# A change to a kernel

A Trainium2 kernel in raw Bass. Each change is traced through the code before it is run; then its result is given, and at the end why.

## The inputs

From the reference program:

~~~python
D_MODEL = 1024
BATCH = 1
SEQ = 512
DEPTH = 2
N_MIXERS = 2
PLE_DIM = 256
CONV_DIM = D_MODEL
CONV_WIDTH = 31
HEAD_DIM = 64
HEADS_PER_GROUP = 8
DILATION_GROUPS = ((128, 1), (512, 4), (2048, 16))
N_GROUPS = len(DILATION_GROUPS)
QKV_DIM = N_GROUPS * HEADS_PER_GROUP * HEAD_DIM
ATTN_OUT_DIM = HEADS_PER_GROUP * HEAD_DIM
BLOCK = 128
ROPE_THETA = 500000.0
ROT_DIM = HEAD_DIM // 4
EPS = 1e-6
NEG_INF = -1e30
N_CONV_LAYERS = (DEPTH + 1) // 2
N_ATTN_LAYERS = DEPTH // 2
OUT_SCALE = (2.0 * DEPTH) ** -0.5
PLE_SCALE = 0.5
DEPTH_2 = 1
CHUNK = 64
ATT_HEADS = 8
ATT_KV_HEADS = 2
ATT_HEAD_DIM = 64
IDX_HEADS = 8
IDX_HEAD_DIM = 64
TOPK_MAX = 256
Q_BLOCK = 128
MLSTM_HEADS = 4
MLSTM_QK_DIM = 64
MLSTM_V_DIM = 128
CONV_WIDTH_2 = 4
MIX_A = ATT_HEADS * ATT_HEAD_DIM
MIX_B = MLSTM_HEADS * MLSTM_V_DIM
D_FF = 2816
D_IN = sum(SPLIT_WIDTHS)
_drawn_inputs = setup_inputs
def setup_inputs(seed=0):
    out = dict(first_inputs(seed))
    for name, value in second_inputs(seed + 1).items():
        if name != "x":
            out[name + "_2"] = value
    return out
def setup_inputs(seed=0):
    import zlib
    import numpy as np
    out = dict(_drawn_inputs(seed))
    spreads = {}
    factors = {'norm_g': 7.191,
     'conv_dw_b': 5.406,
     'conv_ln_g': 8.0,
     'conv_ln_b': 8.0,
     'attn_q_norm': 8.0,
     'attn_k_norm': 8.0,
     'ple_norm_g': 33.731,
     'ffn1_norm_2': 5.276,
     'mix_norm_2': 3.849,
     'q_norm_2': 94.389,
     'k_norm_2': 92.637,
     'idx_k_norm_2': 112.232,
     'conv_b_2': 28.871,
     'b_i_2': 200.0,
     'b_f_2': 39.472,
     'm_head_norm_2': 64.0,
     'ffn2_norm_2': 23.702}
    for name, (base, spread) in spreads.items():
        noise = np.random.default_rng([zlib.crc32(name.encode()), seed]).standard_normal(out[name].shape)
        drawn = base * np.exp(spread * noise) if base else spread * noise
        out[name] = __import__('jax').numpy.asarray(drawn.astype(out[name].dtype))
    for name, factor in factors.items():
        out[name] = (out[name] * factor).astype(out[name].dtype)
    return out
~~~

## The kernel

This version passes the check below. Parts that the changes do not touch are left out, as marked.

~~~python
from collections import defaultdict
from contextlib import ExitStack, contextmanager
import numpy as np
import concourse.bass as bass
from concourse import mybir
P = 128
S = 512
D = 1024
KC = D // P
RING = 4
AHEAD = 3
EPS = 1e-6
# ... lines 13 to 18 left out
GROUPS = 3
TOPK = 128
MH = 4
NQ = S // P
# ... lines 23 to 28 left out
PARAMS = {}
# ... lines 30 to 34 left out
    PARAMS[_name] = _at
    _at += _n
NPARAM = _at
# ... lines 38 to 54 left out
class Counts:
    def __init__(self):
        self.n, self.rate, self.i = defaultdict(int), {}, None
    def at(self, sem, off=0):
        v = self.n.get(sem, 0) + off
        if self.i is not None and self.rate.get(sem, 0):
            if v <= 0 and not isinstance(sem, str):
                raise ValueError(f"a wait in a loop against {v}: {sem.name}")
            return self.i * self.rate[sem] + v
        return v
    def up(self, sem, by=1):
        self.n[sem] = self.n.get(sem, 0) + by
        return self.at(sem)
    @contextmanager
    def repeat(self, eng, times, rates):
        before = dict(self.n)
# ... lines 71 to 76 left out
        if made != {s: r for s, r in rates.items() if r}:
            raise ValueError("rates: " + str({(s if isinstance(s, str) else s.name): r for s, r in made.items()}))
# ... lines 79 to 87 stand in the diff
             10: ("h", 2), 13: ("h", 3)}
MIX_TILES = (("v", 3), ("kv", 0), ("q", 0), ("o", 0), ("q", 1), ("q", 2), ("o", 1), ("q", 3), ("kv", 2), ("o", 2),
# ... lines 90 to 95 left out
FILL_NO = {u: n for n, u in enumerate(FILL)}
# ... lines 97 to 100 left out
def build(nc, weights, x_in, ple_in, pos_in, params_in, consts_in, masks_in, out, spill):
    ctx = ExitStack()
    with ctx:
        def sb(name, shape, dt=F32):
            return ctx.enter_context(nc.sbuf_tensor(name, shape, dt))
        def sem(name):
            return ctx.enter_context(nc.semaphore(name))
        X = sb("X", [P, KC, S])
        def scope(*specs):
            with ExitStack() as s:
                return [s.enter_context(nc.sbuf_tensor(n, sh, dt)) for n, sh, dt in specs]
# ... lines 112 to 119 left out
        par = sb("par", [P, NPARAM])
        con = sb("con", [P, NCONST])
        sq = sb("sq", [P, 2, S])
        tmp = sb("tmp", [P, 2, S])
# ... lines 124 to 126 left out
        rx = sb("rx", [P, S])
        ps = ctx.enter_context(nc.psum_tensor("ps", [P, 8, S], F32))
# ... lines 129 to 135 left out
        with ExitStack() as s_first:
            ex, at_C, at_S = [s_first.enter_context(nc.sbuf_tensor(n, [P, S], F32)) for n in ("ex", "at_C", "at_S")]
            G_hi, G_lo, pl_P1 = scope(("G_hi", [P, KC, S], F32R), ("G_lo", [P, KC, S], F32R),
# ... lines 139 to 146 left out
            _, _, _, rp = scope(("rp_Y", [P, KC, S], F32), ("rp_G", [P, KC, S], F32), ("rp_raw", [P, 4, S], F32),
                                ("rp", [P, 5, S], F32))
            (at_raw, at_pair, at_mask, at_T, at_SG, at_Sm, at_PT, at_st, at_Yh, at_Yl, at_V) = scope(
                ("at_raw", [P, 12, S], F32), ("at_pair", [P, 2, S], F32), ("at_mask", [P, 4, 768], F32),
# ... lines 151 to 157 stand in the diff
            def keep(n, sh, dt):
                return s_mix.enter_context(nc.sbuf_tensor(n, sh, dt))
            N_hi, N_lo = keep("N_hi", [P, KC, S], F32R), keep("N_lo", [P, KC, S], F32R)
            IW = keep("IW", [P, NQ, 8], F32)
            ds_kvi = keep("ds_kvi", [P, 3, S], F32)
            ds_st, ds_mx = keep("ds_st", [P, 32, 4], F32), keep("ds_mx", [P, 8], F32)
            ds_U = X
            with ExitStack() as s_ml:
                ml_U, ml_k, ml_m, ml_h, ml_EB, ml_cT = [s_ml.enter_context(nc.sbuf_tensor(n, sh, F32)) for n, sh in (
                    ("ml_U", [P, 12, S]), ("ml_k", [HEAD, MH, S]), ("ml_m", [4, 2, S]), ("ml_h", [P, S]),
                    ("ml_EB", [P, S]), ("ml_cT", [P, NQ, 4]))]
                ml_sm, ml_g = scope(("ml_sm", [P, S], F32), ("ml_g", [4, 4, S], F32))
                ml_NM, ml_NMd, ml_E = scope(("ml_NM", [P, S], F32), ("ml_NMd", [P, NQ, P], F32),
# ... lines 171 to 181 left out
        tile_done = sem("tile_done")
        read_out = sem("read_out")
        ended = {e: sem(f"ended_{e}") for e in ("act", "dve", "pe", "pool")}
        act_chain = sem("act_chain")
        dve_chain = sem("dve_chain")
        gated = sem("gated")
        sq_done = sem("sq_done")
        sq_used = sem("sq_used")
# ... lines 190 to 195 left out
        var_done = sem("var_done")
# ... lines 197 to 217 left out
        v_turned = sem("v_turned")
        v_copied = sem("v_copied")
# ... lines 220 to 224 left out
        gates_in = sem("gates_in")
# ... lines 226 to 231 left out
        max_made = sem("max_made")
        max_copied = sem("max_copied")
# ... lines 234 to 237 left out
        sums_made = sem("sums_made")
        h_done = sem("h_done")
# ... lines 240 to 247 left out
                if v and s not in (tile_done, read_out, "prep", "tile") and s not in landed:
# ... lines 249 to 289 left out
        V0 = GROUPS * 4
        def attention_over(k, chunk=(), unit=()):
            for kind, sems in (("chunk", chunk), ("unit", unit)):
                for s in sems:
# ... lines 294 to 299 stand in the diff
            return t[:, bass.ds(j, 1), :]
        def flat(ap):
            return ap.rearrange("p a b -> p (a b)")
        @block.sync
        def _(sp):
# ... lines 305 to 308 left out
            sp.dma_start(par[:, PARAMS["w_mq"]:NPARAM], params_in[:, PARAMS["w_mq"]:NPARAM]).then_inc(late_loaded, 16)
# ... lines 310 to 322 left out
        def _(pool):
# ... lines 324 to 327 left out
        def _(act):
            k = Counts()
            k.up(x_summed)
            def link(instr):
                instr.then_inc(act_chain, 1)
                act.wait_ge(act_chain, k.up(act_chain))
            def copy(out_ap, in_ap):
                return act.activation(out_ap, in_ap, ACT.Copy)
            def prep():
                n = k.n.get("prep", 0)
                s = n % RING
                act.wait_ge(landed[s], k.up(landed[s], 16))
                if n >= RING:
                    act.wait_ge(tile_done, k.at("prep", 1 - RING))
                copy(w_hi[:, s, :], w_raw[:, s, :]).then_inc(hi_done, 1)
                k.up("prep")
            def prep_rates(tiles, **more):
                return {"prep": tiles, **{landed[s]: 4 * tiles for s in range(RING)}}
            def square(src):
                n = k.n.get(sq_done, 0)
                if n >= 2:
                    act.wait_ge(sq_used, k.at(sq_done, -1))
                act.activation(sq[:, n % 2, :], src, ACT.Square).then_inc(sq_done, 1)
                k.up(sq_done)
            def logs():
                act.preload_act_table_set("natural_log_exp_and_others")
            def guess(bank, scale, made=None, times=1):
# ... lines 355 to 359 left out
                act.activation(r0[:, :], r0[:, :], ACT.Exp, scale=-0.5).then_inc(r0_done, 1)
                k.up(r0_done)
            def guess_var():
                act.wait_ge(var_done, k.up(var_done))
                link(act.activation(r0[:, :], var[:, :], ACT.Ln))
                act.activation(r0[:, :], r0[:, :], ACT.Exp, scale=-0.5).then_inc(r0_done, 1)
                k.up(r0_done)
# ... lines 367 to 374 left out
            def new_x(m, n, hi, gain, made):
                act.wait_ge(made, k.up(made))
                if hi is not None:
                    for j in range(m, m + n):
                        act.activation(hi[:, j, :], X[:, j, :], ACT.Copy, scale=col(gain, j)).then_inc(split_hi, 1)
                        k.up(split_hi)
                square_x(m, n)
            def split(dst, src_slot=None, src=None):
                act.wait_ge(tmp_done, k.up(tmp_done))
                copy(dst, tmp[:, src_slot, :] if src is None else src).then_inc(split_hi, 1)
# ... lines 385 to 390 left out
            def ple(hi, gain):
# ... lines 392 to 394 left out
                for u in range(KC):
                    k.up(tile_done)
                    act.wait_ge(read_out, k.up(read_out))
                    act.activation(sq[:, u % 2, :], tmp[:, u % 2, :], ACT.Sigmoid).then_inc(gated, 1)
                    k.up(gated)
                    if u < KC - 1:
                        prep()
# ... lines 402 to 411 stand in the diff
                        act.dma_start(spill[:, u:u + 1, :], X[:, u:u + 1, :]).then_inc(x_kept, 16)
            def ffn_up():
                logs()
                guess(4, 1.0 / D)
                with k.repeat(act, FF // 2, {scaled: 2, tmp_done: 2, gated: 2, split_hi: 2, **prep_rates(4)}) as i:
                    for j in range(2):
# ... lines 418 to 423 left out
                        copy(chunk(mid_hi, 2 * i + j), tmp[:, j:j + 1, :]).then_inc(split_hi, 1)
                        k.up(split_hi)
            act.dma_start(par[:, 0:PARAMS["w_mq"]], params_in[:, 0:PARAMS["w_mq"]]).then_inc(par_loaded, 16)
# ... lines 427 to 431 left out
            for q in range(4):
                act.wait_ge(x_loaded[q], 16)
                if q >= 2:
                    act.wait_ge(sq_used, q - 1)
                act.activation((sq, tmp)[q % 2][:, :, :], X[:, 2 * q:2 * q + 2, :], ACT.Square).then_inc(sq_done, 1)
# ... lines 437 to 447 left out
            copy(pl_hi[:, :, :], pl_raw[:, :, :]).then_inc(act_out, 1)
            k.up(act_out)
            k.up(dve_out)
            for c in range(KC):
                act.wait_ge(tile_done, k.up(tile_done, 2))
# ... lines 453 to 464 left out
                copy(cv_yh[:, c % 2, PAD:PAD + S], cv_a[:, c % 2, :]).then_inc(y_hi, 1)
                k.up(y_hi)
                prep()
                act.wait_ge(tile_done, k.up(tile_done))
# ... lines 469 to 477 left out
            def projected(t):
                act.wait_ge(tile_done, k.up(tile_done))
                for q in range(2):
# ... lines 481 to 483 left out
                    copy(dst, src).then_inc(read_out, 1)
# ... lines 485 to 513 left out
                    projected(3)
                    act.dma_start(rp[:, 0, :].bitcast(I32), pos_in.to_broadcast([P, S])).then_inc(pos_loaded, 16)
# ... lines 516 to 522 stand in the diff
                    act.activation(at_C[:, :], rp[:, 4, :], ACT.Sin).then_inc(angles_used, 1)
            prep()
            adds_to_x(1, G_hi, "ple_g0", between=angles)
# ... lines 526 to 533 left out
            normed = k.n[n_done]
            for c in range(5):
                a = c - 1
                for j in range(SLOTS):
# ... lines 538 to 542 left out
                    for step in ((1, 2) if c == 4 else (2, 1)):
                        if a < 0 or not 0 <= j - step < UNITS:
                            continue
                        if step == 2:
                            act.wait_ge(t_done, UNITS * a + j - 1)
                            copy(at_PT[:, :], flat(ps[:, 4:6, :])[:, 0:768]).then_inc(pt_done, 1)
# ... lines 549 to 556 left out
                    if v is not None:
                        pair = c if j else a
                        act.wait_ge(v_turned, GROUPS * pair + v + 1)
                        copy(at_V[:, 3 * (pair % 2) + v, :], ps[:, 1, :]).then_inc(v_copied, 1)
                    if c < 4 and j - 1 in SUM_SLOT:
                        k.up(sq_used)
                        guess_var()
                    if j == 0 and a >= 1:
                        split(at_Yh[:, a - 1, :], 0)
                    if c < 4:
                        k.up(tile_done)
                        k.up(read_out)
                        if j == 9:
                            act.wait_ge(read_out, k.at(read_out))
# ... lines 571 to 577 stand in the diff
                            raw = at_raw[:, 6 * (c % 2) + QK_TILES.index(j), :]
# ... lines 579 to 584 stand in the diff
                                act.wait_ge(n_done, normed + n - 1)
                            for h in range(2):
# ... lines 587 to 601 stand in the diff
            stage_end(act, "act", k, 6)
            begin(k, 7)
# ... lines 604 to 607 left out
            adds_to_x(3, H_hi, "mix", keep=True)
# ... lines 609 to 627 left out
            for t in range(13):
# ... lines 629 to 632 left out
                if 0 <= t - 5 < MH:
# ... lines 634 to 636 left out
                    copy(ml_k[:, h, :], ps[0:HEAD, 7, :]).then_inc(qk_copied, 1)
                if 0 <= t - 2 < MH:
                    act.wait_ge(conv_done, t - 1)
                    act.activation(ml_U[:, t - 2, :], ml_h[:, :], ACT.Silu).then_inc(xc_done, 1)
                if t == 6:
                    act.wait_ge(gates_in, 1)
# ... lines 643 to 648 left out
                if t == 10:
                    act.wait_ge(small_turned, 2)
                    copy(ml_cT[:, :, :], ps[:, 4, 0:16].rearrange("p (b h) -> p b h", h=4)).then_inc(small_copied, 1)
                if t == 12:
                    act.wait_ge(v_turned, V0 + 1)
                    copy(ml_U[:, 4, :], ps[:, 5, :]).then_inc(v_copied, 1)
                if t > RAW_TILES:
                    prep()
                if t >= RAW_TILES:
# ... lines 658 to 661 left out
                    act.wait_ge(tile_done, k.up(tile_done))
                    copy(first_out(t), ps[:, bank_of(TILES0[9] + t), :]).then_inc(read_out, 1)
# ... lines 664 to 676 left out
            logs()
            for s_ in range(15):
# ... lines 679 to 698 stand in the diff
                        last = act.activation(ml_E[:, at.start:at.start + P], ml_NMd[:, b, :], ACT.Exp,
                                              bias=ml_cT[:, b, h:h + 1])
                        if b < NQ - 1:
                            last = act.activation(ml_E[:, at.start + P:at.stop], ml_NM[:, P * (b + 1):S], ACT.Exp,
                                                  bias=ml_cT[:, b, h:h + 1])
                        last.then_inc(decay_done, 1)
# ... lines 705 to 713 stand in the diff
                    act.activation(mix_out(s_), ps[:, (s_ + 1) % 2, :], ACT.Sigmoid if gate else ACT.Copy)\
                        .then_inc(read_out, 1)
# ... lines 716 to 718 left out
                if phase == 2 and h:
                    split(yb_hi[:, h - 1, :], 1)
                if HEAD_SUMS.get(s_ + 1, "h")[0] == "c":
                    act.wait_ge(read_out, k.at(read_out))
                    square(dsa_chunk(HEAD_SUMS[s_ + 1][1])[0])
# ... lines 724 to 730 left out
            for u in range(32):
# ... lines 732 to 735 left out
                copy(ds_PT[:, u % 2, 0:n], ps[:, 6 + u % 2, 0:n]).then_inc(pt_done, 1)
# ... lines 737 to 745 left out
                if u - 1 in FILL and FILL[u - 1][0] != "pb":
                    kind, n = FILL[u - 1]
                    act.wait_ge(tile_done, TILES0[10] + FILL_NO[u - 1] + 1)
                    copy(mb[:, n, :] if kind == "gb" else gate_a(n), ps[:, FILL_NO[u - 1] % 2, :]).then_inc(read_out, 1)
# ... lines 750 to 767 left out
            for m in range(4):
                prep()
                act.wait_ge(tmp_done, k.up(tmp_done))
                copy(m_hi[:, 2 * m:2 * m + 2, :], mb[:, 2 * m:2 * m + 2, :]).then_inc(split_hi, 1)
# ... lines 772 to 785 left out
        def _(dve):
            k = Counts()
            k.up(x_summed)
            def link(instr):
                instr.then_inc(dve_chain, 1)
                dve.wait_ge(dve_chain, k.up(dve_chain))
            def prep():
                n = k.n.get("prep", 0)
                s = n % RING
                dve.wait_ge(hi_done, k.up(hi_done))
                dve.tensor_tensor(w_lo[:, s, :], w_raw[:, s, :], w_hi[:, s, :].bitcast(F32), ALU.subtract)\
                    .then_inc(lo_done, 1)
                k.up("prep")
            def prep_rates(tiles):
                return {"prep": tiles, hi_done: tiles}
# ... lines 801 to 805 left out
            def refine(to):
                link(dve.tensor_tensor(to[:, :], r0[:, :], r0[:, :], ALU.mult))
                link(dve.scalar_tensor_tensor(to[:, :], to[:, :], -0.5, var[:, :], ALU.mult, ALU.mult))
                dve.scalar_tensor_tensor(to[:, :], to[:, :], 1.5, r0[:, :], ALU.add, ALU.mult).then_inc(rs_done, 1)
                dve.wait_ge(rs_done, k.up(rs_done))
            def head_var(bank):
                dve.wait_ge(sq_used, k.up(sq_used))
                dve.scalar_tensor_tensor(var[:, :], ps[:, bank, :], 1.0 / HEAD, ex[:, :], ALU.mult, ALU.add)\
                    .then_inc(var_done, 1)
                dve.wait_ge(var_done, k.up(var_done))
# ... lines 816 to 827 left out
            def split_x(m, n, hi, lo, gain):
                if hi is not None:
                    for j in range(m, m + n):
                        dve.wait_ge(split_hi, k.up(split_hi))
                        dve.scalar_tensor_tensor(lo[:, j, :], X[:, j, :], col(gain, j), hi[:, j, :].bitcast(F32),
                                                 ALU.mult, ALU.subtract).then_inc(split_lo, 1)
                        k.up(split_lo)
                sum_x(n)
# ... lines 836 to 843 left out
            def normed(gain, hi=H_hi, lo=H_lo, between=()):
                for c in range(KC + 1):
                    if c < KC:
                        if c >= 2:
                            dve.wait_ge(split_lo, k.at(split_lo))
                        dve.scalar_tensor_tensor(tmp[:, c % 2, :], X[:, c, :], col(gain, c), rx[:, :], ALU.mult,
                                                 ALU.mult).then_inc(tmp_done, 1)
                        k.up(tmp_done)
                    if c:
                        split(lo[:, c - 1, :], tmp[:, (c - 1) % 2, :], hi[:, c - 1, :])
                    if c in between:
                        between[c]()
            def ple(pl_P, hi, lo, gain):
# ... lines 857 to 859 left out
                for u in range(KC):
# ... lines 861 to 863 left out
                    dve.wait_ge(tile_done, k.up(tile_done))
                    dve.tensor_tensor(tmp[:, v, :], ps[:, bank_of(k.n["prep"] - AHEAD - 1), :], rx[:, :], ALU.mult)\
                        .then_inc(read_out, 1)
                    k.up(read_out)
                    if u:
                        split_x(u - 1, 1, hi, lo, gain)
                    dve.wait_ge(gated, k.up(gated))
                    link(dve.tensor_tensor(tmp[:, v, :], sq[:, v, :], pl_P[:, u, :], ALU.mult))
                    add_x(u, 1, tmp[:, v:v + 1, :], 1.0, x_new)
                split_x(KC - 1, 1, hi, lo, gain)
# ... lines 874 to 891 stand in the diff
                newton(4, 1.0 / D, rx)
                with k.repeat(dve, FF // 2, {scaled: 2, read_out: 2, tmp_done: 2, gated: 2, split_hi: 2, split_lo: 2,
                                             tile_done: 4, **prep_rates(4)}) as i:
                    for j in range(2):
                        prep()
                        dve.wait_ge(tile_done, k.up(tile_done))
                        dve.tensor_tensor(sq[:, j, :], ps[:, bank_of(k.n["prep"] - AHEAD - 1), :], rx[:, :],
# ... lines 899 to 901 left out
                        dve.wait_ge(tile_done, k.up(tile_done))
                        dve.tensor_tensor(tmp[:, j, :], ps[:, bank_of(k.n["prep"] - AHEAD - 1), :], rx[:, :],
                                          ALU.mult).then_inc(read_out, 1)
                        dve.wait_ge(read_out, k.up(read_out))
                        dve.wait_ge(gated, k.up(gated))
                        dve.tensor_tensor(tmp[:, j, :], sq[:, j, :], tmp[:, j, :], ALU.mult).then_inc(tmp_done, 1)
# ... lines 908 to 922 left out
            for c in range(KC):
# ... lines 924 to 953 left out
                dve.wait_ge(tile_done, TILES0[0] + CONV0[c + 1])
                dve.tensor_tensor(cv_Y[:, c, :], cv_acc[:, 0, :], ps[:, 5, :], ALU.add).then_inc(y_done, 1)
# ... lines 956 to 1030 left out
            for c in range(5):
                a = c - 1
                for j in range(SLOTS):
                    if c < 4 and j - 1 in SUM_SLOT:
                        head_var(1)
                    if a >= 0 and 0 <= j - 1 < UNITS:
# ... lines 1037 to 1041 left out
                        bank, probs = unit_home(a, u)
                        link(dve.tensor_tensor_reduce(
                            out=probs, in0=flat(ps[:, bank:bank + 2, :])[:, 0:768], in1=at_mask[:, u % 4, :],
                            scale=HEAD ** -0.5, scalar=TAKEN, op0=ALU.add, op1=ALU.max, accum_out=st[:, 0:1]))
                        dve.tensor_scalar(st[:, 1:2], st[:, 0:1], -1.0, None, ALU.mult).then_inc(m_done, 1)
                    if c < 4:
                        prep()
                        if c == 0 and j == 0:
                            newton(4, 1.0 / D, rx)
# ... lines 1051 to 1062 stand in the diff
                        dve.tensor_scalar(probs, probs, st[:, 3:4], None, ALU.mult).then_inc(p_done, 1)
                    if c < 4 and j - 1 in SUM_SLOT:
                        head_newton()
                        n = SUM_SLOT[j - 1]
                        raw, pair = at_raw[:, 6 * (c % 2) + n, :], at_pair[:, n % 2, :]
# ... lines 1068 to 1070 left out
                        link(dve.tensor_tensor(raw, raw, even, ALU.mult))
                        link(dve.tensor_tensor(raw, raw, pair, ALU.add))
                        dve.tensor_tensor(raw, raw, rs[:, :], ALU.mult).then_inc(n_done, 1)
# ... lines 1074 to 1077 left out
            attention_over(k, unit=(s_done, m_done, e_done, p_done, t_done, o_done))
            stage_end(dve, "dve", k, 4)
# ... lines 1080 to 1092 stand in the diff
            ple(pl_P1, H_hi, H_lo, "ffn1")
            stage_end(dve, "dve", k, 6)
# ... lines 1095 to 1098 left out
            adds_to_x(3, 0.5, H_hi, H_lo, "mix")
            stage_end(dve, "dve", k, 8)
            begin(k, 9)
            def first_raw(t):
                dve.wait_ge(tile_done, TILES0[9] + t + 1)
                dve.tensor_tensor(first_out(t), ps[:, bank_of(TILES0[9] + t), :], rx[:, :], ALU.mult)\
                    .then_inc(read_out, 1)
            prep()
# ... lines 1107 to 1113 stand in the diff
            def to_bias(acc):
                link(dve.tensor_scalar(acc, acc, TAKEN, -NEG, ALU.is_equal, ALU.mult))
                link(dve.tensor_scalar(acc, acc, NEG, None, ALU.add))
            def top_rounds(s_):
                b = TOP_ROUNDS[s_]
                acc = allowed(b)
                for _ in range(2):
# ... lines 1121 to 1154 left out
            for t in range(13):
                if t > RAW_TILES:
                    prep()
# ... lines 1158 to 1170 stand in the diff
                        dve.wait_ge(xc_done, h)
                    link(dve.tensor_scalar(ml_h[:, :], ml_U[:, h, :], col("conv2", 4 * h + 3), col("conv2_b", h),
                                           ALU.mult, ALU.add))
                    for tap in (1, 2, 3):
                        instr = dve.scalar_tensor_tensor(ml_h[:, tap:S], ml_U[:, h, 0:S - tap],
                                                         col("conv2", 4 * h + 3 - tap), ml_h[:, tap:S],
                                                         ALU.mult, ALU.add)
# ... lines 1178 to 1183 stand in the diff
                    link(dve.scalar_tensor_tensor(g[:, 1, :], g[:, 1, :], 0.0, ml_m[:, 0, :], ALU.min, ALU.subtract))
                    link(dve.memset(g[:, 3, :], 1.0))
                    link(dve.tensor_tensor_scan(g[:, 2, :], g[:, 3, :], g[:, 1, :], 0.0, ALU.mult, ALU.add))
# ... lines 1187 to 1190 left out
                if t == IDX_TILE + 2:
                    newton(4, 1.0 / HEAD, rs, sq_used)
                    dve.scalar_tensor_tensor(ds_kvi[:, 1, :], ds_kvi[:, 1, :], col("idx_norm"), rs[:, :], ALU.mult,
# ... lines 1194 to 1200 left out
            for s_ in range(15):
                h, phase = divmod(s_, 3)
                if s_ - 1 in HEAD_SUMS:
                    dve.wait_ge(sq_used, k.up(sq_used))
                    dve.tensor_scalar(var[:, :], ps[:, 7, :], 1.0 / (P if HEAD_SUMS[s_ - 1][0] == "h" else HEAD), EPS,
                                      ALU.mult, ALU.add).then_inc(var_done, 1)
                    dve.wait_ge(var_done, k.up(var_done))
# ... lines 1208 to 1210 left out
                if phase == 0 and h:
# ... lines 1212 to 1215 left out
                    dve.tensor_tensor(ml_h[:, :], ps[:, 2, :], tmp[:, 0, :], ALU.mult).then_inc(h_done, 1)
                    dve.wait_ge(h_done, h)
                if phase == 1 and h < MH:
                    dve.wait_ge(max_copied, h + 1)
# ... lines 1220 to 1254 left out
            def gate(u):
                m = FILL[u][1]
                dve.wait_ge(tile_done, TILES0[10] + FILL_NO[u] + 1)
# ... lines 1258 to 1290 left out
            for m in range(4):
                prep()
                dve.wait_ge(gated, k.up(gated))
                dve.wait_ge(tile_done, k.up(tile_done))
# ... lines 1295 to 1297 left out
                dve.tensor_tensor(y, y, g, ALU.add).then_inc(tmp_done, 1)
# ... lines 1299 to 1313 left out
        def _(pe):
            k = Counts()
            k.up(x_summed)
            def tile(groups, arriving=None, room=None):
# ... lines 1318 to 1320 left out
                for bank, first, last, blocks in groups:
                    if room is not None and bank in room:
                        pe.wait_ge(read_out, room[bank])
# ... lines 1324 to 1331 left out
                mm.then_inc(tile_done, 1)
            def two_tiles(banks, hi, lo, arriving, order, first_done=None):
# ... lines 1334 to 1336 left out
                for which, b in order:
# ... lines 1338 to 1345 left out
                    if b == KC - 1:
                        mm.then_inc(tile_done, 1)
# ... lines 1348 to 1351 left out
            def held_back(late, filling):
                first, second = [(0, b) for b in range(KC)], [(1, b) for b in range(KC)]
# ... lines 1354 to 1372 left out
            def norm(bank=4):
                pe.wait_ge(x_summed, k.at(x_summed))
                pe.matmul(ps[:, bank, :], ones, var[:, :], start=True, stop=True).then_inc(x_totalled, 1)
# ... lines 1376 to 1389 left out
            def down(first, last_pair):
                for m in range(KC):
                    pe.wait_ge(read_out, max(first if m // 2 % 2 == last_pair // 2 else first - 1, k.at(read_out, -3)))
# ... lines 1393 to 1398 left out
            def up():
                for u in range(2):
                    pe.wait_ge(read_out, k.at(read_out, -1))
                    tile([(bank_of(k.n["tile"]), True, True, blocks(H_hi, H_lo))], None if u else arrivals())
                    if u == 0:
                        norm()
                    tile([(bank_of(k.n["tile"]), True, True, blocks(H_hi, H_lo))])
                    k.up(read_out)
                with k.repeat(pe, FF // 2 - 1, {"tile": 4, lo_done: 4, read_out: 2}):
                    for u in range(2):
                        pair(H_hi, H_lo)
                k.up(split_lo, FF)
            begin(k, 0)
            pe.wait_ge(con_loaded, 16)
            for q in range(4):
# ... lines 1414 to 1416 left out
                mm.then_inc(sq_used, 1)
# ... lines 1418 to 1487 left out
            normed, gated_out = k.n[n_done], k.n[split_lo]
            def unit_scores(a, j):
# ... lines 1490 to 1492 left out
                if j == 0:
                    pe.wait_ge(n_done, normed + len(QK_TILES) * (a + 1))
                elif a < 3:
                    pe.wait_ge(m_done, UNITS * a + j)
                elif j == 1:
                    pe.wait_ge(read_out, k.at(read_out))
                    pe.wait_ge(v_copied, GROUPS * 4)
                    pe.wait_ge(var_done, 4 * len(QK_TILES))
                else:
                    pe.wait_ge(m_done, UNITS * a + j - 1)
                bank = unit_home(a, j)[0]
# ... lines 1504 to 1509 left out
            def unit_values(a, j):
                if 0 <= j - 2 < UNITS:
                    u = j - 2
                    rows, r = slice(HEAD * (u // 4), HEAD * (u // 4) + HEAD), u % 4
                    if u == 0:
                        pe.wait_ge(v_copied, GROUPS * (a + 1))
# ... lines 1516 to 1541 left out
            for c in range(5):
                a = c - 1
                for j in range(SLOTS):
# ... lines 1545 to 1547 left out
                    if c < 4:
                        first = c == 0 and j == 0
# ... lines 1550 to 1552 left out
                        if first:
# ... lines 1554 to 1559 left out
                        unit_values(a, j)
                    if 0 <= a < 3:
# ... lines 1562 to 1578 stand in the diff
            stage_end(pe, "pe", k, 4)
            begin(k, 5)
# ... lines 1581 to 1583 left out
            first_projection(1, (3,)).then_inc(tile_done, 1)
# ... lines 1585 to 1606 left out
            def turn_values(h, bank):
                pe.wait_ge(read_out, k.at(read_out, -1))
                if h:
                    pe.wait_ge(v_copied, V0 + h)
                for b in range(NQ):
                    mm = pe.transpose(ps[:, bank, b * P:(b + 1) * P], ml_U[:, 4 + h, b * P:(b + 1) * P], ident)
                mm.then_inc(v_turned, 1)
            for t in range(13):
# ... lines 1615 to 1618 left out
                elif t == RAW_TILES:
                    pe.wait_ge(read_out, max(READ0[9] - 3 + bank_of(k.n["tile"]), k.at(read_out, -2)))
# ... lines 1621 to 1654 left out
                if t >= 10:
                    b = t - 9
                    if t == 10:
                        pe.wait_ge(read_out, k.at(read_out, -1))
                        pe.wait_ge(n_done, k.up(n_done))
                        pe.wait_ge(qk_copied, MH)
                    for h in range(8):
# ... lines 1662 to 1664 left out
                        pe.matmul(ps[:, 6 + h % 2, 0:P * (b + 1)], ds_U[rows, 4 + h // 2, b * P:(b + 1) * P],
                                  ds_kvi[rows, 1, 0:P * (b + 1)], start=True, stop=True).then_inc(pe_out, 1)
# ... lines 1667 to 1669 left out
            def scores(u):
# ... lines 1671 to 1674 left out
                pe.matmul(ps[:, 4 + u % 2, 0:P * (b + 1)], ds_U[rows, c, b * P:(b + 1) * P],
                          ds_kvi[rows, 0, 0:P * (b + 1)], start=True, stop=True).then_inc(s_done, 1)
                k.up(s_done)
            for s_ in range(15):
                h, phase = divmod(s_, 3)
# ... lines 1680 to 1689 left out
                if phase == 0 and h < MH:
                    if h == 0:
                        pe.wait_ge(small_copied, 2)
                        pe.wait_ge(v_copied, V0 + 2)
# ... lines 1694 to 1699 left out
                    mm.then_inc(max_made, 1)
                if phase == 1 and h < MH:
                    pe.wait_ge(max_copied, h + 1)
                    pe.wait_ge(qk_copied, MH)
# ... lines 1704 to 1707 left out
                if phase == 2 and h < MH:
                    if h:
                        pe.wait_ge(h_done, h)
# ... lines 1711 to 1716 left out
                if s_ == 9:
                    pe.wait_ge(var_done, k.at(var_done))
# ... lines 1719 to 1721 left out
                    mm.then_inc(v_turned, 1)
                if s_ in HEAD_SUMS:
                    if s_ > min(HEAD_SUMS):
                        pe.wait_ge(var_done, k.at(var_done))
                    if s_ == 2:
                        pe.wait_ge(v_copied, V0 + MH)
                    if s_ == 10:
                        pe.wait_ge(v_copied, V0 + MH + 1)
# ... lines 1730 to 1748 left out
            pe.wait_ge(var_done, k.at(var_done))
# ... lines 1750 to 1826 left out
def _arrays(x, p, positions, norm_g, conv_w_in, conv_dw, conv_dw_b, conv_ln_g, conv_ln_b, conv_w_out, attn_w_in,
# ... lines 1828 to 1833 left out
    at = [0]
    def put(tiles):
        n, width = len(tiles), tiles.reshape(len(tiles), P, -1).shape[2]
        weights[at[0]:at[0] + n, :, :width] = tiles.reshape(n, P, width)
        at[0] += n
    def paired(a, b):
        return np.stack([_tiles(a), _tiles(b)], axis=1).reshape(-1, P, a.shape[0])
# ... lines 1841 to 1853 left out
    for c in range(KC):
        put(np.stack([t[s + c] for s in (0, KC, 2 * KC)]))
        for d in range(DIAG[c]):
            diag = np.zeros((1, P, 8, P), f)
            for n, tap in enumerate(PE_TAPS[c][8 * d:8 * d + 8]):
                diag[0, np.arange(P), n, np.arange(P)] = conv_dw[0][CONV_W - 1 - tap, P * c:P * (c + 1)]
            put(diag)
    put(wide(ple_w_proj[0]))
    put(wide(ple_w_proj[1]))
# ... lines 1863 to 1869 stand in the diff
    w = w_in_2[0]
    q, kk, v, iq, ik, iw, mx, mv, mi, mf, mo, ga, gb = np.split(
        w, np.cumsum([512, 128, 128, 512, 64, 8, 512, 512, 4, 4, 512, D]), axis=1)
# ... lines 1873 to 1875 left out
    parts = {"v": _tiles(mv), "o": _tiles(mo), "q": _tiles(q[:, heads]),
# ... lines 1877 to 1941 left out
~~~

## The check

Each version is built for the chip and then run in the instruction-level simulator with its race detector on. The run must end, and the outputs must be finite and agree with the reference within bounds. A version can fail by a data race, a semaphore race, a deadlock, NaN or inf, wrong values, a read of memory that it has not written, or a refusal by the build. The simulator fills memory that was never written with NaN and refuses most reads of bytes that still belong to an earlier tile.

## Change 1, to the kernel above

~~~diff
--- before.py
+++ after.py
@@ -79,9 +79,10 @@
         for s, r in made.items():
             self.n[s] = before.get(s, 0) + r * times
 SLOTS = 10
-QK_TILES = (0, 1, 3, 4, 6, 7)
+QK_TILES = (0, 1, 3, 4, 5, 6)
+V_TILES = (2, 7, 8)
 SUM_SLOT = {t + 1: n for n, t in enumerate(QK_TILES)}
-V_SLOT = {3 * g + 3: g for g in range(GROUPS)}
+V_SLOT = {t + 1: g for g, t in enumerate(V_TILES)}
 UNITS = 8
 IDX_TILE = 5
 HEAD_SUMS = {2: ("c", 0), 3: ("c", 2), 4: ("h", 0), 5: ("c", 3), 6: ("c", 4), 7: ("h", 1), 8: ("c", 5),
@@ -151,7 +152,6 @@
                 ("at_T", [P, 2, S], F32), ("at_SG", [P, 2, S], F32),
                 ("at_Sm", [P, 768], F32), ("at_PT", [P, 768], F32), ("at_st", [P, 4, 4], F32),
                 ("at_Yh", [P, 4, S], F32R), ("at_Yl", [P, 4, S], F32R), ("at_V", [P, 6, S], F32))
-            at_vT = tmp[:, 1, :]
         mid_hi, mid_lo = scope(("mid_hi", [P, FF, S], F32R), ("mid_lo", [P, FF, S], F32R))
         m_hi, m_lo = scope(("m_hi", [P, KC, S], F32R), ("m_lo", [P, KC, S], F32R))
         with ExitStack() as s_mix:
@@ -294,6 +294,8 @@
                     k.n[s] = k.n.get(s, 0) + TIMES[kind]
         def bank_of(tile):
             return tile % 4
+        def value_rows(c, g):
+            return at_SG[:, c % 2, :] if g == 1 else tmp[:, 1, :]
         def slot_bank(j):
             return 7 * (j % 2)
         def chunk(t, j):
@@ -402,10 +404,10 @@
                     new_x(u, 1, hi, gain, x_new)
             def adds_to_x(parts, hi, gain, squared=True, between=None, keep=False):
                 for u in range(KC):
+                    for _ in range(parts):
+                        prep()
                     if between is not None:
                         between(u)
-                    for _ in range(parts):
-                        prep()
                     if squared:
                         new_x(u, 1, hi, gain, read_out)
                     if keep:
@@ -516,7 +518,7 @@
             stage_end(act, "act", k, 1)
             begin(k, 2)
             def angles(u):
-                if u == 6:
+                if u == KC - 1:
                     act.wait_ge(angles_done, 2)
                     act.activation(at_S[:, :], at_C[:, :], ACT.Sin).then_inc(angles_used, 1)
                     act.wait_ge(angles_used, 1)
@@ -571,7 +573,7 @@
                             act.activation(at_SG[:, c % 2, :], at_SG[:, c % 2, :], ACT.Silu).then_inc(gated, 1)
                             k.up(gated)
                             logs()
-                        elif j % 3 == 2:
+                        elif j in V_TILES:
                             pass
                         else:
                             act.wait_ge(tile_done, k.at(tile_done))
@@ -579,6 +581,7 @@
                             copy(raw, ps[:, slot_bank(j), :]).then_inc(read_out, 1)
                             act.wait_ge(read_out, k.at(read_out))
                             n = len(QK_TILES) * c + QK_TILES.index(j)
+                            square(raw)
                             if n == 0:
                                 act.wait_ge(dve_out, k.at(dve_out))
                             if n >= 2:
@@ -587,15 +590,14 @@
                                 for to, of in ((0, 8), (8, 0)):
                                     act.dma_start(at_pair[h * HEAD + to:h * HEAD + to + 8, n % 2, :],
                                                   raw[h * HEAD + of:h * HEAD + of + 8, :])                                        .then_inc(pair_loaded[n % 2], 16)
-                            square(raw)
             split(at_Yh[:, 3, :], 0)
             attention_over(k, unit=(m_done, e_done, t_done, pt_done, o_done), chunk=(n_done,))
             stage_end(act, "act", k, 4)
             begin(k, 5)
             act.dma_start(pl_P1[:, :, :], spill).then_inc(restored, 16)
             for m in range(4):
+                new_x(2 * m, 2, G_hi, "ple_g1", read_out)
                 prep()
-                new_x(2 * m, 2, G_hi, "ple_g1", read_out)
             stage_end(act, "act", k, 5)
             begin(k, 6)
             ple(H_hi, "ffn1")
@@ -679,20 +681,24 @@
                 h, phase = divmod(s_, 3)
                 if s_ < len(MIX_TILES):
                     prep()
-                if s_ - 1 in HEAD_SUMS:
-                    k.up(sq_used)
-                    guess_var()
+                if s_ == 10:
+                    act.wait_ge(v_turned, V0 + MH + 1)
+                    copy(ds_kvi[:, 2, :], ps[:, 7, :]).then_inc(v_copied, 1)
                 if s_ < 3:
                     act.wait_ge(v_turned, V0 + s_ + 2)
                     copy(ml_U[:, 5 + s_, :], ps[:, 5 if s_ == 0 else 7, :]).then_inc(v_copied, 1)
-                if phase == 1 and h:
-                    act.wait_ge(h_done, h)
-                    square(ml_h[:, :])
                 if phase == 1 and h < MH:
                     act.wait_ge(max_made, h + 1)
                     copy(ml_NM[:, :], ps[:, 5, :])
                     act.activation(ml_EB[:, :], ps[:, 4, :], ACT.Exp).then_inc(max_copied, 1)
                     act.wait_ge(max_copied, h + 1)
+                if s_ - 1 in HEAD_SUMS:
+                    k.up(sq_used)
+                    guess_var()
+                if phase == 1 and h:
+                    act.wait_ge(h_done, h)
+                    square(ml_h[:, :])
+                if phase == 1 and h < MH:
                     act.wait_ge(diag_done, h + 1)
                     for b in range(NQ):
                         at = key_block(b)
@@ -705,9 +711,6 @@
                 if s_ == 14:
                     exps(0)
                     exps(1)
-                if s_ == 10:
-                    act.wait_ge(v_turned, V0 + MH + 1)
-                    copy(ds_kvi[:, 2, :], ps[:, 7, :]).then_inc(v_copied, 1)
                 if s_ < len(MIX_TILES):
                     act.wait_ge(tile_done, k.up(tile_done))
                     gate = MIX_TILES[s_][0] == "o"
@@ -874,18 +877,24 @@
             def adds_to_x(parts, scale, hi, lo, gain, squared=True, between=None, moved=()):
                 if squared:
                     link(dve.memset(var[:, :], 0.0))
-                for u in range(KC):
+                def aside(u):
                     for _ in range(parts):
                         prep()
                     if u and squared:
                         split_x(u - 1, 1, hi, lo, gain)
                     if between is not None:
                         between(u)
-                    dve.wait_ge(tile_done, k.up(tile_done, parts))
-                    bank = bank_of(k.n["prep"] - AHEAD - 1) if parts == 1 else u % 4
+                for u in range(KC):
+                    bank = bank_of(k.n["prep"] - AHEAD) if parts == 1 else u % 4
                     if u < len(moved):
                         bank += moved[u]
+                    first = parts == 1 and u < KC - 1
+                    if not first:
+                        aside(u)
+                    dve.wait_ge(tile_done, k.up(tile_done, parts))
                     add_x(u, 1, ps[:, bank:bank + 1, :], scale, read_out)
+                    if first:
+                        aside(u)
                 if squared:
                     split_x(KC - 1, 1, hi, lo, gain)
             def ffn_up():
@@ -1051,12 +1060,16 @@
                             link(dve.tensor_scalar(ex[:, :], var[:, :], EPS, None, ALU.mult))
                         k.up(tile_done)
                         k.up(read_out)
-                        if j == 9 or j % 3 == 2:
+                        if j == 9 or j in V_TILES:
                             dve.wait_ge(tile_done, k.at(tile_done))
                         if j == 9:
+                            dve.wait_ge(v_turned, GROUPS * c + 2)
                             dve.tensor_tensor(at_SG[:, c % 2, :], ps[:, slot_bank(j), :], rx[:, :], ALU.mult).then_inc(read_out, 1)
-                        elif j % 3 == 2:
-                            dve.tensor_tensor(at_vT, ps[:, slot_bank(j), :], rx[:, :], ALU.mult).then_inc(read_out, 1)
+                        elif j in V_TILES:
+                            g = V_TILES.index(j)
+                            if g == 2 or g == 0 and c:
+                                dve.wait_ge(v_turned, GROUPS * c + (g == 2))
+                            dve.tensor_tensor(value_rows(c, g), ps[:, slot_bank(j), :], rx[:, :], ALU.mult).then_inc(read_out, 1)
                     if a >= 0 and 0 <= j - 1 < UNITS:
                         dve.wait_ge(e_done, UNITS * a + u + 1)
                         link(dve.reciprocal(st[:, 3:4], st[:, 2:3]))
@@ -1080,13 +1093,14 @@
             begin(k, 5)
             link(dve.memset(var[:, :], 0.0))
             for m in range(4):
+                if m == 3:
+                    split_x(4, 2, G_hi, G_lo, "ple_g1")
                 dve.wait_ge(tile_done, k.up(tile_done))
                 b = 2 * (m % 2)
                 add_x(2 * m, 2, ps[:, b:b + 2, :], 1.0, read_out)
+                if m:
+                    split_x(6 if m == 3 else 2 * m - 2, 2, G_hi, G_lo, "ple_g1")
                 prep()
-                if m:
-                    split_x(2 * m - 2, 2, G_hi, G_lo, "ple_g1")
-            split_x(6, 2, G_hi, G_lo, "ple_g1")
             stage_end(dve, "dve", k, 5)
             begin(k, 6)
             dve.wait_ge(restored, 16)
@@ -1107,7 +1121,7 @@
             newton(4, 1.0 / D, rx)
             first_raw(0)
             prep()
-            normed("mix", N_hi, N_lo, {4: prep, KC: prep})
+            normed("mix", N_hi, N_lo, {4: prep})
             def top_eight(acc):
                 link(dve.max(ds_mx[:, :], acc))
                 link(dve.match_replace(acc, ds_mx[:, :], acc, TAKEN))
@@ -1158,13 +1172,6 @@
                 elif 0 < t < RAW_TILES:
                     first_raw(t)
                 dve.wait_ge(read_out, k.up(read_out))
-                if t == 0:
-                    dve.tensor_copy(ml_g[:, 0, :], ml_sm[32:36, :])
-                    link(dve.tensor_copy(ml_g[:, 1, :], ml_sm[64:68, :]))
-                    link(dve.tensor_scalar(ml_g[:, 0, :], ml_g[:, 0, :], par[0:4, PARAMS["b_i"]:PARAMS["b_i"] + 1],
-                                           None, ALU.add))
-                    dve.tensor_scalar(ml_g[:, 1, :], ml_g[:, 1, :], par[0:4, PARAMS["b_f"]:PARAMS["b_f"] + 1],
-                                      None, ALU.add).then_inc(gates_in, 1)
                 if 1 <= t <= MH:
                     h = t - 1
                     if h:
@@ -1178,6 +1185,15 @@
                         if tap < 3:
                             link(instr)
                     instr.then_inc(conv_done, 1)
+                    if h == 0:
+                        prep()
+                if t == MH + 1:
+                    dve.tensor_copy(ml_g[:, 0, :], ml_sm[32:36, :])
+                    link(dve.tensor_copy(ml_g[:, 1, :], ml_sm[64:68, :]))
+                    link(dve.tensor_scalar(ml_g[:, 0, :], ml_g[:, 0, :], par[0:4, PARAMS["b_i"]:PARAMS["b_i"] + 1],
+                                           None, ALU.add))
+                    dve.tensor_scalar(ml_g[:, 1, :], ml_g[:, 1, :], par[0:4, PARAMS["b_f"]:PARAMS["b_f"] + 1],
+                                      None, ALU.add).then_inc(gates_in, 1)
                 if t == 7:
                     dve.wait_ge(logs_done, 1)
                     g = ml_g
@@ -1562,17 +1578,21 @@
                         unit_scores(a, j)
                     if c < 4 and j in V_SLOT:
                         g = V_SLOT[j]
-                        pe.wait_ge(var_done, len(QK_TILES) * c + 2 * g + 2)
+                        pe.wait_ge(read_out, k.at(read_out, -1))
+                        if g == 2:
+                            pe.wait_ge(v_copied, GROUPS * c + 2)
+                        else:
+                            pe.wait_ge(var_done, len(QK_TILES) * c + (2, 6)[g])
                         for b in range(NQ):
-                            v = at_vT[:, b * P:(b + 1) * P] if g == 0 else at_vT[:, b:S:4]
+                            v = value_rows(c, g)[:, b * P:(b + 1) * P] if g == 0 else value_rows(c, g)[:, b:S:4]
                             mm = pe.transpose(ps[:, 1, b * P:(b + 1) * P], v, ident)
                         mm.then_inc(v_turned, 1)
                     if c < 4 and j in SUM_SLOT:
                         n = len(QK_TILES) * c + SUM_SLOT[j]
                         if n:
                             pe.wait_ge(var_done, n)
-                        if n > 1:
-                            pe.wait_ge(v_copied, n // 2)
+                        if j == 4 or j == 1 and c:
+                            pe.wait_ge(v_copied, GROUPS * c + (j == 4))
                         sum_squares(0, 1, 1, head_ones)
             attention_over(k, unit=(s_done, m_done, p_done, t_done, pt_done, o_done), chunk=(r0_done, rs_done, n_done, var_done))
             k.up(split_lo, 4)
@@ -1863,7 +1883,7 @@
     put(_tiles(conv_w_out[0]))
     put(_tiles(ple_w_gate[0]))
     t = _tiles(attn_w_in[0])
-    put(np.stack([t[n] for c in range(4) for n in [s + 4 * g + c for g in range(3) for s in (0, 12, 24)] + [36 + c]]))
+    put(np.stack([t[n] for c in range(4) for n in [s + c for s in (0, 12, 24, 4, 16, 8, 20, 28, 32, 36)]]))
     put(wide(attn_w_out[0]))
     put(_tiles(ple_w_gate[1]))
     ffn(ffn1_w_gate_2, ffn1_w_up_2, ffn1_w_down_2)
~~~

### Trace

1. The hunks in order.
 - Tile tables: `QK_TILES` (0,1,3,4,5,6), `V_TILES` (2,7,8), hence `V_SLOT` {3:0, 8:1, 9:2}.
 - `at_vT` becomes `value_rows`: `at_SG[:, c % 2, :]` for g=1, else `tmp[:, 1, :]`.
 - ACT `adds_to_x`: `prep` before `between`; `angles` moves to u=7.
 - ACT attention: `square(raw)` ahead of the pair DMAs.
 - ACT stage 5: `new_x` before `prep`.
 - ACT mix loop: the bank-7 value copy and the `ml_NM`/`ml_EB` writes come before `guess_var` and before `h_done`.
 - DVE `adds_to_x`: add first, then `aside`.
 - DVE attention: new `v_turned` waits.
 - DVE stage 5: splits move.
 - DVE stage 9: one `prep` and the gate rows move.
 - PE: new waits on bank 1.
 - Host: tile order.

2. Host order against the tables. For chunk c the list is c + (0,12,24,4,16,8,20,28,32,36): q0, k0, v0, q1, k1, q2, k2, v1, v2, gate. `V_TILES.index` gives 2→0, 7→1, 8→2, and `QK_TILES.index` keeps q/k pairs in raw slots 0..5. Weights and consumers agree.

3. Bank 1 in one chunk. Sums run in slots 1, 2, 4, 5, 6, 7 and turns in 3, 8, 9.
 - Turn 0 waits `var_done` 6c+2, so sums 0 and 1 are read.
 - Slot 4 waits `v_copied` 3c+1.
 - Turn 1 waits `var_done` 6c+6.
 - Turn 2 waits `v_copied` 3c+2.
 - Next chunk's slot 1 waits `v_copied` 3(c+1).
 For c=0, 1 and 3 these are 2/1/6/2, 8/4/12/5 and 20/10/24/11. Every reuse has a reader's count.

4. Are the value rows overwritten before their transpose? Tile 8 rewrites `tmp[:, 1, :]` after `v_turned >= 3c+1`. Tile 2 of the next chunk waits 3c in its own numbering, all three previous turns. Tile 9 rewrites `at_SG` after 3c+2, which is turn 1. Tile 7 replaces the gate of chunk c-2, whose output `split(at_Yh[:, a - 1, :], 0)` belongs to ACT's slot 0 of chunk c. The multiply itself is left out.

5. Can slot 9 lock? PE turn 1 in slot 8 needs tile 7 read and the `head_var` with which DVE begins j=8. ACT copies turn 1 in j=9 before its j=9 wait on `read_out`; PE turn 2 follows. DVE's j=9 wait needs only turn 1. No cycle. The lines that choose `v` on ACT are left out; `pair = c if j else a` fits copying slot 9's turn at j=0.

6. Can `read_out` in the new PE wait be met by a wrong increment? At turn 0, tile 3 could be read by ACT before tile 2 by DVE. But ACT's `guess_var` at j=3 follows DVE's `head_var` at j=3, which is after tile 2, and `var_done` 6c+2 is waited too. Tiles 7, 8 and 9 are all read by DVE in FIFO order. Closed.

7. Pair buffers with consecutive q/k tiles: tile 5 is n=4 and waits for n=2 (tile 3), finished by DVE in j=5. That needs ACT's `guess_var` in j=5, already issued, and the DMA from j=3. `square(raw)` now goes ahead of the wait, so PE's sum is not held.

8. DVE `adds_to_x`, one part: the old bank used `prep-AHEAD-1` after one prep, the new uses `prep-AHEAD` before it, the same number. Trips u=0 and 3 add, then prep, and trip 3 splits u-1. Trip 7 does `aside` first, then adds, then splits 7. ACT's `new_x(u)` begins with a wait for add u. `angles` at 7 runs before `new_x(7)`, so even a DVE `between` that waits for the sine can be served.

9. Stage 5: DVE adds 0; adds 1 and splits chunks 0,1; adds 2 and splits 2,3; splits 4,5, adds 3, splits 6,7. ACT's `new_x` for m=2 needs add 2, which precedes the split of 4,5. ACT's prep after `new_x` matches DVE's prep after its splits. No cycle is visible.

10. Stage 9: the removed `KC: prep` returns at t=1, so the count is kept. `gates_in` rises at t=5 and ACT waits for it at t=6. DVE then uses `ml_g` at t=7. `ml_sm` shares space with `ml_NM`, but that is first written in the later loop. Closed.

11. ACT mix loop: which waits left the front of the `ml_EB` write? Before, at s_=4 (h=1), ACT did `guess_var()`, then `act.wait_ge(h_done, h)` and `square`, and only then `copy(ml_NM...)` and `act.activation(ml_EB[:, :], ps[:, 4, :], ACT.Exp)`. Now the order is `max_made >= 2`, `ml_NM`, `ml_EB`, `max_copied`, then `guess_var` and `h_done >= 1`. `ml_EB` has a single slot, `[P, S]`, for all heads.

12. Who last reads head 0's `ml_EB`? Head 0's result is formed by DVE at s_=3, phase 0, ending in `dve.tensor_tensor(ml_h[:, :], ps[:, 2, :], tmp[:, 0, :], ALU.mult).then_inc(h_done, 1)`. The lines that fill `tmp[:, 0, :]` are left out. The exponential of bank 4 is not used in ACT's decays, which read only `ml_NMd`, `ml_NM` and `ml_cT`; a denominator floor just before `h_done` is the place left for it.

13. Does `max_made` imply that DVE read? PE increments it in phase 0 (s_=3). PE's printed wait on `h_done` is in phase 2 (s_=5), too late. PE's sum at s_=3 waits for the `var_done` that DVE raises at the top of s_=3, before the phase-0 block. ACT's `guess_var` at s_=3 waits for the same early increment. The `var_done` that follows DVE's phase-0 block is raised at s_=4, and ACT now waits for it after writing `ml_EB`. ACT's tile read at s_=3 depends on weights prepared three tiles earlier. The Trainium skill's architecture page says that engines run in parallel and are ordered only through semaphores, so no printed line keeps the write behind the read. Some waits before PE's max matmul are left out.

14. `ml_NM` in the same move: its DVE reader makes `ml_NMd` and raises `diag_done`, awaited by ACT in the previous head. That one stays ordered, leaving `ml_EB` alone exposed, at s_=4, 7 and 10.

15. The moved bank-7 value copy at s_=10 has its own wait `V0 + MH + 1`, and the PE sum of slot 10 waits for it. Closed.

16. Weighing: the attention reorder carries matching waits everywhere. The mix-loop move takes the `h_done` and `var_done` waits away from the rewrite of the single `ml_EB`. The likely first failure is an unordered ACT write against the DVE read of the preceding head's `ml_EB`. The reserve is that the read itself and part of PE's waits are in lines left out.

Verdict before the run: it fails with a data race (chance of passing: 36 in 100).

### Result

The version failed with a data race.

~~~text
RaceCondition: Single-core race (core 0)
WRITE(ml_EB) without proper synchronization with prior op READ(ml_EB) which is DVE instruction #1229, but this WRITE is only synchronized with DVE instructions through #1227.
Prior Instruction I-4814 : DVE TensorScalarPtr wait:S[sums_made]>=1 out=[dt.float32@tmp_set:[[1024, 128], [1, 512]]] in=[dt.float32@ps_set+1536:[[4096, 128], [1, 512]], -1, dt.float32@ml_EB_set:[[512, 128], [1, 512]]] op0=AluOpType.mult reverse0=False op1=AluOpType.max reverse1=False apply_transpose=False is_tensor_scalar_addr=False is_scalar_tensor_tensor=True is_tensor_tensor_scan=False negate_second_output=False  update:S[dve_chain]++1
Current Instruction I-1794 : ACT Activation out=[dt.float32@ml_EB_set:[[512, 128], [1, 512]]] in=[dt.float32@ps_set+2048:[[4096, 128], [1, 512]], 0, 1, 0] func=ActivationFunctionType.Exp  update:S[max_copied]++1
~~~

## Trying a fix

Steps 11 to 13 found this fault. The ACT `Exp` write of `ml_EB` (I-1794) is ordered only through DVE #1227, while DVE #1229 (I-4814, `sums_made>=1`) reads it. The repair must put a wait for `h_done >= h` before that write.

~~~diff
--- before.py
+++ after.py
@@ -691,4 +691,6 @@
                     act.wait_ge(max_made, h + 1)
                     copy(ml_NM[:, :], ps[:, 5, :])
+                    if h:
+                        act.wait_ge(h_done, h)
                     act.activation(ml_EB[:, :], ps[:, 4, :], ACT.Exp).then_inc(max_copied, 1)
                     act.wait_ge(max_copied, h + 1)
~~~

DVE raises `h_done` for a head only after its read of `ml_EB`, in phase 0, one slot before the rewrite, so the wait orders writes at `s_` 4, 7 and 10. That product needs nothing from ACT's later phase 1, so no cycle is visible, and no count changes. `guess_var` still follows the copies, as the change intended. The remaining risk is a second fault in left-out lines that this race hid, which seems small. Chance of passing: 86 in 100.

The patched version passed the check.

The pass confirms that the added wait clears the reported race and that no other fault shows in this check. It settles nothing about a chip. The patch cures the fault: `ml_NM` is still written before the wait, and `guess_var()` still follows both writes. That the read precedes `h_done`, and that the product needs nothing later from ACT, rests partly on left-out DVE lines. The message's `dve_chain` increment fits that order.

## Why change 1 failed

The deciding rule, from the Trainium skill's architecture page, is that engines run in parallel and are ordered only through semaphores. Before the change, `act.wait_ge(h_done, h)` stood ahead of the `ml_EB` write and held it behind DVE's read for the preceding head at `s_` 4, 7 and 10. At `s_` 4 and 7 `guess_var()` stood ahead of it too and was enough by itself; at `s_` 10 it is not called, because 9 is not in `HEAD_SUMS`. On a chip the unpatched order could let head 0's denominator use head 1's exponential. Whether that timing occurs was not run.

The trace in hindsight. The forecast was right, and steps 11 to 13 decided it. Step 12 inferred the reader from left-out lines, and the message confirms it: a multiply by -1 and a maximum against `ml_EB`, written to `tmp`. Step 13 held back on part of PE's waits before `max_made`; the message shows that they bring ordering no further than #1227. Step 14's claim that the `ml_NM` reader raises `diag_done` rests on left-out lines; the patched version still writes `ml_NM` before the new wait, and it passed. Steps 4 and 5 also leaned on left-out lines, for the `at_SG` multiply and the choice of `v`.

To carry over. When a write to a buffer with one slot for all heads moves ahead of waits, find the previous head's last reader on another engine and check that a wait still in front of the write covers it.
